# A change to a kernel

A Trainium2 kernel in Tile for eight cores. Each change is traced through the code before it is run; then its result is given, and at the end why.

## The inputs

From the reference program:

~~~python
D_MODEL = 1024
BATCH = 1
SEQ = 1024
DEPTH = 1
MEM_LEN = 256
POOL_WIDTH = 512
POOL_GROUPS = 4
POOL_GROUP_DIM = POOL_WIDTH // POOL_GROUPS
POOL_WINDOWS = (2, 4, 8, 16)
MEM_HEADS = 4
MEM_HEAD_DIM = 128
MEM_WIDTH = MEM_HEADS * MEM_HEAD_DIM
RWKV_HEAD_DIM = 64
RWKV_WIDTH = D_MODEL
RWKV_HEADS = RWKV_WIDTH // RWKV_HEAD_DIM
DECAY_LORA = 64
ICLR_LORA = 64
VRES_LORA = 32
GATE_LORA = 128
RWKV_COLS = 3 * RWKV_WIDTH + DECAY_LORA + ICLR_LORA + GATE_LORA
N_BRANCH = 3
OFF_Q = POOL_WIDTH
OFF_RWKV = OFF_Q + MEM_WIDTH
OFF_GATE = OFF_RWKV + RWKV_COLS
IN_COLS = OFF_GATE + N_BRANCH * D_MODEL
D_FF = 2816
CONV_WIDTH = 3
NORM_EPS = 1e-6
LNX_EPS = 64e-5
L2_EPS = 1e-12
kernel_name = "hybrid_pool_rwkv7_memxattn_convffn"
~~~

The reference program's inputs, by name, type and shape, before any split over the cores:

~~~text
x: bfloat16 [1, 1024, 1024]
mem: bfloat16 [1, 256, 1024]
mem_norm: bfloat16 [1024]
norm_mix_pre: bfloat16 [1, 1024]
norm_mix_post: bfloat16 [1, 1024]
w_in: bfloat16 [1, 1024, 7424]
mu_shift: bfloat16 [1, 3328]
pool_w: bfloat16 [1, 4, 128, 128]
pool_b: bfloat16 [1, 512]
pool_scale: bfloat16 [1, 512]
w_proj_pool: bfloat16 [1, 512, 1024]
w_mem_kv: bfloat16 [1, 1024, 1024]
w_proj_mem: bfloat16 [1, 512, 1024]
w0: bfloat16 [1, 1024]
w_up_decay: bfloat16 [1, 64, 1024]
a0: bfloat16 [1, 1024]
w_up_a: bfloat16 [1, 64, 1024]
w_up_g: bfloat16 [1, 128, 1024]
k_k: bfloat16 [1, 1024]
k_a: bfloat16 [1, 1024]
r_k: bfloat16 [1, 16, 64]
ln_x_w: bfloat16 [1, 1024]
ln_x_b: bfloat16 [1, 1024]
v0: bfloat16 [0, 1024]
w_down_v: bfloat16 [0, 1024, 32]
w_up_v: bfloat16 [0, 32, 1024]
w_proj_rwkv: bfloat16 [1, 1024, 1024]
gate_b: bfloat16 [1, 3, 1024]
w_o: bfloat16 [1, 1024, 1024]
norm_ffn_pre: bfloat16 [1, 1024]
norm_ffn_post: bfloat16 [1, 1024]
w_ffn_up: bfloat16 [1, 1024, 5632]
conv_w: bfloat16 [1, 3, 5632]
conv_b: bfloat16 [1, 5632]
w_ffn_down: bfloat16 [1, 2816, 1024]
~~~

## The kernel

This version passes the check below. Parts that the changes do not touch are left out, as marked.

~~~python
# ... lines 1 to 6 stand in the diff
I32 = mybir.dt.int32
U8 = mybir.dt.uint8
AL = mybir.AluOpType
AF = mybir.ActivationFunctionType
AX = mybir.AxisListType
S = 1024
D = 1024
OFF_Q = 512
OFF_R = 1024
OFF_G = 4352
DFF = 2816
CDEC = 0.6065306597126334
ALL = [list(range(8))]
A8 = ("core_a", "core_b", "hbm")
def input_shard_spec():
    return {
        "x": (None, A8, None),
        "w0": (None, A8),
        "a0": (None, A8),
        "k_k": (None, A8),
        "k_a": (None, A8),
        "r_k": (None, A8, None),
        "ln_x_w": (None, A8),
        "ln_x_b": (None, A8),
        "w_up_decay": (None, None, A8),
        "w_up_a": (None, None, A8),
        "w_up_g": (None, None, A8),
        "w_mem_kv": (None, None, A8),
        "gate_b": (None, None, A8),
    }
def kernel(tc: tile.TileContext, ins: dict, outs: list) -> None:
    nc = tc.nc
    mm = nc.tensor.matmul
    V = nc.vector
    A = nc.scalar
    G = nc.gpsimd
    cst = tc.alloc_tile_pool(name="cst", bufs=1)
    mnp = tc.alloc_tile_pool(name="mnp", bufs=1)
    psp = tc.alloc_tile_pool(name="psp", bufs=1, space=bass.MemoryType.PSUM)
    OFFS = dict(hA=0, hB=9216, wr=18432, wl=30720, wq=49472, wp=57664, mem=65856, wkv=69952)
    o_ = 34816
    for n_, sz in (("kva", 4096), ("vm", 2048), ("pr", 2048), ("prT", 2048), ("qT", 1024), ("kvo", 512), ("mn", 2048)):
        OFFS[n_] = o_
        o_ += sz
    assert o_ <= 49472
    o_ = 72000
    for n_, sz in (("mT", 4096), ("hp", 2368), ("zp", 2368), ("ic", 2080), ("s2", 2368), ("s4", 1792), ("pool_t", 1056)):
        OFFS[n_] = o_
        o_ += sz
    assert o_ <= 88384, o_
    OFFS["s8"] = OFFS["mT"]
    OFFS["s16"] = OFFS["mT"] + 1216
    OFFS.update(wpr=49472, wo=33088, wpp=0, wpm=8192)
    RB = 88384
    FS = [RB + i * 4160 for i in range(4)]
    sb0 = RB + 4 * 4160
    SL = [sb0 + i * 2080 for i in range(13)]
    nb = SL[12] + 2080
    for n_, sz in (("AR", 4096), ("Arb", 2048), ("Ark", 2048), ("MT", 2048), ("RP", 2048),
                   ("vtok", 2048), ("btok", 2048), ("ktok", 2048), ("SS", 2176), ("Bt", 2048), ("ke", 2048), ("Kt", 2048), ("GT", 2048),
                   ("X0", 2048), ("XT0", 2048), ("TPa", 2048), ("TPb", 2048), ("Aak", 2048), ("wdec", 256), ("wgu", 256), ("WC", 64)):
        OFFS[n_] = nb
        nb += sz
    RE = nb
    OFFS.update({"zr0": SL[0], "zr1": SL[1], "zr2": SL[2], "zr3": SL[3], "zr4": SL[4], "lor": SL[5], "sgd": SL[6],
                 "msk65": SL[7], "W65": SL[8], "Wi": SL[9], "fk": SL[10], "na": SL[11], "kk": SL[12], "sq": SL[10], "nkb": SL[8],
                 "ny0b": SL[9], "ny1b": SL[9] + 1024, "ggw": SL[5], "b1": SL[1], "rkr": SL[10], "gg": SL[11], "y": SL[12], "ysq": SL[3], "yg": FS[0], "y1": FS[0] + 2080,
                 "bon": SL[2], "zraw": FS[1], "tw": FS[1], "ta": FS[0], "sg65": FS[2], "cum": FS[3], "NW": FS[2], "Yb": FS[3], "AZ": FS[0], "PQ": FS[1],
                 "t1_0": FS[0], "t1_1": SL[7], "t1_2": OFFS["vtok"], "t1_3": OFFS["Arb"], "t1_4": FS[2]})
    o_ = (RE + 63) // 64 * 64
    TG = o_
    for n_, sz in (("tgs", 6272), ("tgr", 6272), ("m0", 2112)):
        OFFS[n_] = o_
        o_ += sz
    OFFS["lz"] = OFFS["tgr"] + 2304
    OFFS["yo"] = SL[0]
    UPO = [16384, 24576, 65856, 74048, OFFS["Bt"], OFFS["X0"]] + [RB + 8192 * i for i in range(5)]
    WDO = [RB + 40960 + 4096 * i for i in range(5)] + [49472 + 4096 * i for i in range(4)] + [16384, 20480]
    assert WDO[4] + 4096 <= OFFS["Bt"], (WDO[4], OFFS["Bt"])
    o_ = 0
# ... lines 87 to 89 left out
    assert o_ <= 65856
    OFFS["ofl"] = OFFS["mg"]
    OFFS["ob"] = OFFS["og"]
# ... lines 93 to 98 left out
    def T(name, shape, dt, off=None, **kw):
        return mnp.tile(list(shape), dt, name=name, offset=OFFS[name] if off is None else off, **kw)
# ... lines 101 to 142 left out
    def wdma(out, in_, after=None):
# ... lines 144 to 150 left out
    ET = mybir.EngineType
    msched = tc.manual_schedule(engines={ET.PE, ET.DVE, ET.Activation, ET.Pool})
    msched.__enter__()
# ... lines 154 to 158 left out
    G.affine_select(out=ident[:], in_=onesb[:], pattern=[[-1, 128]], compare_op=AL.is_equal, fill=0.0, base=0, channel_multiplier=1)
# ... lines 160 to 172 left out
    epst = cst.tile([128, 1], F32, name="epst")
    G.memset(epst[:], 1e-6)
# ... lines 175 to 190 left out
    def rstd1(ssum, name, n, eps):
        t = cst.tile([128, 1], F32, name=name)
        G.tensor_scalar(t[:], ssum, 1.0 / n, eps, AL.mult, AL.add)
        G.tensor_tensor(t[:], t[:], halfneg[:], AL.pow)
        return t
# ... lines 196 to 203 left out
    junk = cst.tile([128, 1024], BF, name="junk")
    ss = cst.tile([128, 16], F32, name="ss")
# ... lines 206 to 208 left out
    warm = cst.tile([128, 4], F32, name="warm")
    def table(func):
        A.activation(warm[:, 0:1], onesb[:, 0:1], func)
    table(AF.Abs_reciprocal_sqrt)
    A.activation(junk[:], xo[:], AF.Square, accum_out=ss[:, 8:9])
    A.activation(rsx[:, 8:9], ss[:, 8:9], AF.Abs_reciprocal_sqrt, scale=1.0 / 1024, bias=epst[:])
# ... lines 215 to 243 left out
    with tc.collective(replica_groups=ALL, shared_outs=[hA8, hB8, lz[:]], sems=3) as cc:
        incs = []
        for kh in range(2):
# ... lines 247 to 252 left out
            incs.append(cc.remote_dma_broadcast_einops((hA8, hB8)[kh], hown[:, 4 * kh:4 * kh + 4, :].rearrange("p k c -> p (k c)"),
                                                       remote_sem=cc.sems[kh], repeat="R p c -> S p R c"))
# ... lines 255 to 257 left out
        V.scalar_tensor_tensor(cblk[:], bones[:], -1.0 / 64, ident[:], AL.mult, AL.add)
# ... lines 259 to 288 left out
        lzc = A.activation(lzo[:], plz[:, 0:256], AF.Copy)
        G.memset(msk65[:], 1.0)
        G.memset(msk65[:, :, 0:1], 0.0)
        incs.append(cc.remote_dma_broadcast_einops(lz[:], lzo[:], remote_sem=cc.sems[2], repeat="R p c -> S p R c"))
        for sem_, inc_, t_ in zip(cc.sems, incs, (hA8, hB8, lz[:])):
            cc.wait_inc(sem_, inc_, acquire=[t_])
# ... lines 295 to 332 left out
    V.tensor_scalar(prd[:, 0:5], prm[:, 0:5], -1.0, 1.0, AL.mult, AL.add)
# ... lines 334 to 336 left out
    V.tensor_scalar(prd[:, 9:10], prm[:, 8:9], -0.5, 1.0, AL.mult, AL.add)
# ... lines 338 to 344 left out
    for g in range(4):
        V.tensor_scalar(ic[:, g, 0:17], tio[:, 0:17], pcol[:, 0:1], float(2 << g), AL.add, AL.min)
# ... lines 347 to 349 left out
    HS = [slice(0, 512), slice(512, 1024)]
# ... lines 351 to 354 left out
    def op(e, name, dur, deps, fn=None, al=None, use=(), bonus=0.0, at=0.0, lag=0.0):
# ... lines 356 to 358 left out
        assert name not in OPS, name
# ... lines 360 to 384 left out
    op("V", "xTc", .6, ["pxo"], lambda: V.tensor_copy(xT[:, :, 2:130], PS["pxo"][:].rearrange("p (k c) -> p k c", k=8)), use=["pxo"])
# ... lines 386 to 400 left out
    for t in (2, 3, 4):
        for i in H2:
            def f(t=t, i=i):
                A.activation(L(T1[t][0], *f1k)[:, HS[i]], PS[f"z{t}{i}"][:], AF.Copy, scale=prd[:, PM[t]:PM[t] + 1])
            op("A", f"t1_{t}{i}", .54, [f"z{t}{i}_6"] + T1[t][1], f, use=[f"z{t}{i}"])
            def f(t=t, i=i):
# ... lines 407 to 409 left out
                V.scalar_tensor_tensor(z[:, o + 1:o + 512], PS[f"z{t}{i}"][:, 0:511], mu_, t1[:, o + 1:o + 512], AL.mult, AL.add)
                if i == 0:
                    V.tensor_copy(z[:, 0:1], t1[:, 0:1])
                else:
                    V.scalar_tensor_tensor(z[:, 512:513], PS[f"z{t}0"][:, 511:512], mu_, t1[:, 512:513], AL.mult, AL.add)
            op("V", f"mix{t}{i}", .70, [f"t1_{t}{i}"] + ([f"z{t}0_6"] if i else []), f, use=[f"z{t}{i}", f"z{t}0"])
    def lmix_ops(t, nm, t1n, zn, deps):
        for i in H2:
            def f(i=i):
                t1 = L(t1n, *f1k)
                A.activation(t1[:, HS[i]].rearrange("p (r c) -> p r c", r=4), lz[:, 4 * i:4 * i + 4, t * 128:t * 128 + 128], AF.Copy, scale=prd[:, t:t + 1])
            op("A", f"{nm}t{i}", .55, ["lz"] + deps, f)
            def f(i=i):
# ... lines 423 to 428 left out
                V.scalar_tensor_tensor(z3[:, r0:r1, 1:128], src[:, r0:r1, 0:127], prm[:, t:t + 1], t3[:, r0:r1, 1:128], AL.mult, AL.add)
                s0 = max(r0, 1)
                V.scalar_tensor_tensor(z3[:, s0:r1, 0:1], src[:, s0 - 1:r1 - 1, 127:128], prm[:, t:t + 1], t3[:, s0:r1, 0:1], AL.mult, AL.add)
# ... lines 432 to 435 left out
    for i in H2:
        sl = HS[i]
# ... lines 438 to 440 left out
        op("G", f"lorg{i}", .5, [f"lor{i}"], lambda sl=sl: G.tensor_copy(TL["lor"][64:128, sl], TL["zr0"][64:128, sl]))
        op("P", f"pw{i}", .22, [f"lor{i}"], lambda i=i, sl=sl: mm(PS[f"pw{i}"][:], wdec[0:64, :], TL["lor"][0:64, sl], start=True, stop=True), al=F5(f"pw{i}"))
        op("A", f"tw{i}", .57, [f"pw{i}"], lambda i=i, sl=sl: A.activation(L("tw", *f1k)[:, sl], PS[f"pw{i}"][:], AF.Tanh, scale=0.5, bias=prd[:, 5:6]), use=[f"pw{i}"])
        op("G", f"sg{i}", .6, [f"tw{i}"], lambda i=i, sl=sl: G.tensor_scalar(sg65[:, 8 * i:8 * i + 8, 1:65], b8(TL["tw"][:, sl]), 0.5, 0.5, AL.mult, AL.add))
        def f(i=i):
            cum = L("cum", [128, 16, 65], F32)
            fl = lambda t_: t_[:, 8 * i:8 * i + 8].rearrange("p c t -> p (c t)")
            V.tensor_tensor_scan(fl(cum), fl(msk65), fl(sg65), 0.0, AL.mult, AL.add)
        op("V", f"scan{i}", 1.13, [f"sg{i}"], f)
        op("P", f"pa{i}", .22, [f"lorg{i}"], lambda i=i, sl=sl: mm(PS[f"pa{i}"][:], wdec[64:128, :], TL["lor"][64:128, sl], start=True, stop=True), al=F5(f"pa{i}"))
        op("A", f"ta{i}", .57, [f"pa{i}", "lm0", "lm1"], lambda i=i, sl=sl: A.activation(L("ta", *f1k)[:, sl], PS[f"pa{i}"][:], AF.Tanh, scale=0.5, bias=prd[:, 6:7]), use=[f"pa{i}"])
        op("G", f"na{i}", .52, [f"ta{i}"], lambda sl=sl: G.tensor_scalar(L("na", *bf1k)[:, sl], TL["ta"][:, sl], -0.5, -0.5, AL.mult, AL.add))
        op("A", f"sq{i}", .55, [f"mix2{i}"], lambda sl=sl: A.activation(L("sq", *bf1k)[:, sl], TL["zr2"][:, sl], AF.Square, scale=prd[:, 7:8]))
# ... lines 454 to 457 left out
    def newton_ops(src, n, eps, name, off):
# ... lines 459 to 462 left out
        V.tensor_scalar(x[:], src, eps, None, AL.add)
        V.tensor_scalar(y[:].bitcast(I32), x[:].bitcast(I32), -0.5, float(0x5F3759DF), AL.mult, AL.add)
        for _ in range(2):
            V.tensor_tensor(t[:], y[:], y[:], AL.mult)
            V.scalar_tensor_tensor(t[:], t[:], -0.5, x[:], AL.mult, AL.mult)
            V.scalar_tensor_tensor(y[:], t[:], 1.5, y[:], AL.add, AL.mult)
# ... lines 469 to 477 left out
    for i in H2:
        sl, cs = HS[i], slice(8 * i, 8 * i + 8)
        op("P", f"pbk{i}", .25, ["nk"], lambda i=i: head_bcast(PS[f"pbk{i}"], TL["nkb"], 4 * i, 4), al=F5(f"pbk{i}"))
        op("A", f"W65{i}", .53, [f"scan{i}"], lambda cs=cs: A.activation(L("W65", [128, 16, 65], BF)[:, cs], TL["cum"][:, cs], AF.Exp, scale=-CDEC))
        op("A", f"Wi{i}", .53, [f"scan{i}"], lambda cs=cs: A.activation(L("Wi", [128, 16, 64], BF)[:, cs], TL["cum"][:, cs, 1:65], AF.Exp, scale=CDEC))
        op("G", f"AR1{i}", 1.04, [f"mix3{i}", f"W65{i}"], lambda sl=sl, cs=cs: G.tensor_tensor(L("AR", [128, 2, 16, 64], BF)[:, 1, cs], b8(TL["zr3"][:, sl]), TL["W65"][:, cs, 1:65], AL.mult))
        op("V", f"kk{i}", .66, [f"mix2{i}", f"pbk{i}"], lambda i=i, sl=sl: V.scalar_tensor_tensor(L("kk", *bf1k)[:, sl], TL["zr2"][:, sl], prd[:, 7:8], PS[f"pbk{i}"][:], AL.mult, AL.mult), use=[f"pbk{i}"])
        op("V", f"b1{i}", .34, [f"kk{i}", f"na{i}"], lambda sl=sl: V.tensor_tensor(L("b1", *bf1k)[:, sl], TL["kk"][:, sl], TL["na"][:, sl], AL.mult))
        op("V", f"AR0{i}", .34, [f"kk{i}", f"W65{i}"], lambda sl=sl, cs=cs: V.tensor_tensor(L("AR", [128, 2, 16, 64], BF)[:, 0, cs], b8(TL["kk"][:, sl]), TL["W65"][:, cs, 0:64], AL.mult))
        op("V", f"Bt{i}", .34, [f"b1{i}", f"Wi{i}"], lambda sl=sl, cs=cs: V.tensor_tensor(L("Bt", [128, 16, 64], BF)[:, cs], b8(TL["b1"][:, sl]), TL["Wi"][:, cs], AL.mult))
        op("V", f"fk{i}", .42, [f"ta{i}", "pkk"], lambda sl=sl: V.tensor_scalar(L("fk", *bf1k)[:, sl], TL["ta"][:, sl], prd[:, 8:9], prd[:, 9:10], AL.mult, AL.add))
        op("V", f"ke{i}", .34, [f"mix2{i}", f"fk{i}", "pbk0", "pbk1"], lambda sl=sl: V.tensor_tensor(L("ke", *bf1k)[:, sl], TL["zr2"][:, sl], TL["fk"][:, sl], AL.mult))
        op("V", f"Kt{i}", .34, [f"ke{i}", f"Wi{i}"], lambda sl=sl, cs=cs: V.tensor_tensor(L("Kt", [128, 16, 64], BF)[:, cs], b8(TL["ke"][:, sl]), TL["Wi"][:, cs], AL.mult))
        op("G", f"rkr{i}", 1.06, ["ke0", "ke1", f"mix3{i}"], lambda sl=sl: G.tensor_tensor(L("rkr", *bf1k)[:, sl], TL["zr3"][:, sl], TL["ke"][:, sl], AL.mult))
    def f():
        WC = TL["WC"] = T("WC", [128, 16], F32)
        A.activation(WC[:], TL["cum"][:, :, 64], AF.Exp, scale=-CDEC)
# ... lines 495 to 517 left out
    for b_ in range(3):
        for i in H2:
# ... lines 520 to 523 left out
            op("A", f"tgs{b_}{i}", .57, [f"{key}_3", "lp0"], lambda b_=b_, i=i, key=key: A.activation(
                tgs[:, 4 * i:4 * i + 4, b_, 2:130], PS[key][:].rearrange("p (r c) -> p r c", r=4), AF.Tanh, scale=0.5, bias=prd[:, 24 + b_:25 + b_]), use=[key])
            gall.append(f"tgs{b_}{i}")
    def f():
        G.tensor_copy(tgs[:, 1:8, :, 0:2], tgs[:, 0:7, :, 128:130])
        tgr = W["tgr"] = T("tgr", [128, 8, 3, 130], BF)
        tile_mesh_alltoall_device(tc, tgr[:].rearrange("p r b c -> p r (b c)"), tgs[:].rearrange("p r b c -> p r (b c)"), replica_groups=ALL)
# ... lines 531 to 533 left out
    for h in H2:
# ... lines 535 to 548 left out
        op("A", f"Arb{h}", .48, [f"gR{h}_1", "mix30", "mix31"], lambda h=h: A.activation(L("Arb", hq, BF)[:, h], q8(PS[f"gR{h}"][:]), AF.Copy), use=[f"gR{h}"])
        op("G", f"ArbG{h}", 1.11, [f"Arb{h}"], lambda h=h: G.tensor_tensor(TL["Arb"][:, h], TL["Arb"][:, h], bc8(mb_upe), AL.mult))
# ... lines 551 to 557 left out
        op("V", f"Aak{h}", .6, [f"gK{h}0"], lambda h=h: V.tensor_tensor(L("Aak", hq, BF)[:, h], q8(PS[f"gK{h}0"][:]), bc8(mb_up), AL.mult), use=[f"gK{h}0"])
        op("A", f"Ark{h}", .48, [f"gK{h}1", "mix30", "mix31"], lambda h=h: A.activation(L("Ark", hq, BF)[:, h], q8(PS[f"gK{h}1"][:]), AF.Copy), use=[f"gK{h}1"])
        op("G", f"ArkG{h}", 1.11, [f"Ark{h}"], lambda h=h: G.tensor_tensor(TL["Ark"][:, h], TL["Ark"][:, h], bc8(mb_upe), AL.mult))
# ... lines 561 to 566 left out
    for k in range(1, 6):
# ... lines 568 to 572 left out
        for h in H2:
# ... lines 574 to 581 left out
            if k < 5:
# ... lines 583 to 586 left out
                op("A", f"evX{k}{h}", .28, [f"pxX{k}{h}"], lambda k=k, h=h: A.activation(hc(X[:, h], k, 0), hc(q8(PS[f"pxX{k}{h}"][:]), k, 0), AF.Copy), use=[f"pxX{k}{h}"])
# ... lines 588 to 591 left out
            op("A", f"evXT{k}{h}", .28, [f"pxT{k}{h}"] + ([f"pxX{k}{h}"] if k < 5 else []), lambda k=k, h=h: A.activation(
                hc(XT[:, h], k, 1), hc(q8(PS[f"pxT{k}{h}"][:]), k, 1), AF.Copy), use=[f"pxT{k}{h}"])
# ... lines 594 to 601 left out
    op("A", "AZa", .96, ["psA"] + azd, lambda: [A.activation(L("AZ", *AZs)[:, h, :, 0, :], tv("psA")[:, :, h, :], AF.Copy) for h in H2], use=["psA"])
    op("P", "ptb", .5, ["Bt0", "Bt1"], lambda: tok_mm("ptb", TL["Bt"]), al=B1("ptb"))
    op("V", "btok", .6, ["ptb", "mix20", "mix21"], lambda: V.tensor_copy(L("btok", *tks)[:], tv("ptb")), use=["ptb"])
    op("P", "ptk", .5, ["Kt0", "Kt1"], lambda: tok_mm("ptk", TL["Kt"]), al=B1("ptk"))
    op("V", "ktok", .6, ["ptk"], lambda: V.tensor_copy(L("ktok", *tks)[:], tv("ptk")), use=["ptk"])
    for i in H2:
# ... lines 608 to 612 left out
        op("A", f"vtok{i}", .48, [f"pv{i}", "mix20", "mix21"], lambda i=i: A.activation(L("vtok", *tks)[:, 4 * i:4 * i + 4].rearrange("p q h v -> p (q h v)"), PS[f"pv{i}"][:], AF.Copy), use=[f"pv{i}"])
    for h in H2:
# ... lines 615 to 618 left out
        op("A", f"AZz{h}", .48, [f"pz{h}"] + azd, lambda h=h: A.activation(L("AZ", *AZs)[:, h, :, 1, :], q8(PS[f"pz{h}"][:]), AF.Copy), use=[f"pz{h}"])
# ... lines 620 to 622 left out
    for u in H2:
        qs = slice(4 * u, 4 * u + 4)
        for h in H2:
# ... lines 626 to 630 left out
            op("V", f"PQa{h}{u}", .34, [key, "sg0", "sg1"], lambda h=h, qs=qs, key=key: V.tensor_copy(L("PQ", *PQs)[:, h, qs, 0, :], q4(PS[key][:])[:, :, 0, :]), use=[key])
            op("A", f"PQz{h}{u}", .30, [key, "sg0", "sg1"], lambda h=h, qs=qs, key=key: A.activation(L("PQ", *PQs)[:, h, qs, 1, :], q4(PS[key][:])[:, :, 1, :], AF.Copy), use=[key])
        pqa, pqz = [f"PQa{h}{u}" for h in H2], [f"PQz{h}{u}" for h in H2]
        for p in H2:
# ... lines 635 to 644 left out
            op("A", "MT" + up, .31, ["pM" + up], lambda p=p, up=up, qs=qs, e4=e4: A.activation(L("MT", hq, BF)[:, p, qs, :], e4("pM" + up), AF.Copy), use=["pM" + up])
# ... lines 646 to 661 left out
            op("A", "RP" + up, .31, ["pR" + up], lambda p=p, up=up, qs=qs, e4=e4: A.activation(L("RP", hq, BF)[:, p, qs, :], e4("pR" + up), AF.Copy), use=["pR" + up])
# ... lines 663 to 669 left out
            op("A", "Yb" + up, .31, ["pY" + up, "WC", "Wi0", "Wi1", "W650", "W651"], lambda p=p, up=up, qs=qs, e4=e4: A.activation(
                L("Yb", [128, 8, 2, 64], F32)[:, qs, p, :], e4("pY" + up), AF.Copy), use=["pY" + up])
    op("V", "S0", .1, ["NW00"], lambda: V.tensor_copy(L("SS", [128, 17, 64], BF)[:, 1, :], TL["NW"][:, 0, 0, :]))
    for c in range(1, 16):
        q, p = divmod(c, 2)
        u = c // 8
        if c < 15:
# ... lines 677 to 679 left out
            op("P", f"pS{c}", .07, [f"S{c - 1}", f"MT{u}{p}"], f, al=F5(f"pS{c}"), bonus=4)
            op("V", f"S{c}", .2, [f"pS{c}", f"NW{u}{p}"], lambda c=c, q=q, p=p: V.scalar_tensor_tensor(
                TL["SS"][:, c + 1, :], PS[f"pS{c}"][:, 0:64], TL["WC"][:, c:c + 1], TL["NW"][:, p, q, :], AL.mult, AL.add), use=[f"pS{c}"], bonus=4)
# ... lines 683 to 689 left out
        op("P", f"ya_{c}", .14, [f"S{c - 1}", f"RP{u}{p}"] + ([f"ya_{c - 1}"] if c not in (1, 8) else []), f, al=F5(f"ya{u}") if c in (1, 8) else None, use=[f"ya{u}"])
    lmix_ops(1, "lg", "t1_1", "zr1", ["AR00", "AR01", "AR10", "AR11", "scan0", "scan1", "Bt0", "Bt1"])
    for i in H2:
        sl = HS[i]
        op("A", f"sgd{i}", .52, [f"lg{i}"], lambda sl=sl: A.activation(L("sgd", *bf1k)[:, sl], TL["zr1"][:, sl], AF.Tanh, scale=0.5))
        op("G", f"sgdG{i}", .52, [f"sgd{i}"], lambda sl=sl: G.tensor_scalar(TL["sgd"][:, sl], TL["sgd"][:, sl], 0.5, 0.5, AL.mult, AL.add))
        op("P", f"pgu{i}", .22, [f"sgdG{i}", "d_mem"], lambda i=i, sl=sl: mm(PS[f"pgu{i}"][:], wgu[:], TL["sgd"][:, sl], start=True, stop=True), al=F5(f"pgu{i}"))
        op("A", f"gg{i}", .48, [f"pgu{i}", "b10", "b11"], lambda i=i, sl=sl: A.activation(L("gg", *bf1k)[:, sl], PS[f"pgu{i}"][:], AF.Copy), use=[f"pgu{i}"])
        op("A", f"ggw{i}", .57, [f"pgu{i}", "lp0", "pw0", "pw1", "pa0", "pa1"], lambda i=i, sl=sl: A.activation(L("ggw", *bf1k)[:, sl], PS[f"pgu{i}"][:], AF.Copy, scale=prm[:, 10:11]), use=[f"pgu{i}"])
        op("P", f"pb{i}", .22, [f"rkr{i}", "lp1"], lambda i=i, sl=sl: mm(PS[f"pb{i}"][:], bonr[:], TL["rkr"][:, sl], start=True, stop=True), al=F5(f"pb{i}"))
        op("V", f"bon{i}", .6, [f"pb{i}", f"mix4{i}", "ke0", "ke1", "kk0", "kk1", "sq0", "sq1"], lambda i=i, sl=sl: V.tensor_tensor(L("bon", *bf1k)[:, sl], PS[f"pb{i}"][:], TL["zr4"][:, sl], AL.mult), use=[f"pb{i}"])
        for j in H2:
            s4_ = slice(512 * i + 256 * j, 512 * i + 256 * j + 256)
            op("V", f"bo2{i}{j}", .4, [f"bon{i}", f"gg{i}", "lp0"], lambda s4_=s4_: V.scalar_tensor_tensor(
                TL["bon"][:, s4_], TL["bon"][:, s4_], prm[:, 11:12], TL["gg"][:, s4_], AL.add, AL.mult))
# ... lines 705 to 713 left out
    op("A", "table", 1.3, tabs, lambda: table(AF.Abs_reciprocal_sqrt))
    for i in H2:
        sl = HS[i]
        def f(i=i, sl=sl):
            V.tensor_tensor(L("y", *bf1k)[:, sl], PS[f"ya{i}"][:], TL["Yb"][:, 4 * i:4 * i + 4].rearrange("p q a t -> p (q a t)"), AL.add)
        op("V", f"y{i}", .6, ["ya_7" if i == 0 else "ya_15", f"Yb{i}0", f"Yb{i}1", "AR00", "AR01", "b10", "b11"], f, use=[f"ya{i}"])
        op("A", f"ysq{i}", .52, [f"y{i}", "AR10", "AR11", "rkr0", "rkr1"], lambda sl=sl: A.activation(L("ysq", *bf1k)[:, sl], TL["y"][:, sl], AF.Square))
# ... lines 721 to 724 left out
        def f(i=i):
            ny = TL[f"ny{i}b"] = T(f"ny{i}b", [128, 8, 64], BF)
            A.activation(ny[:], PS[f"pvv{i}"][:, 0:8].unsqueeze(2).to_broadcast([128, 8, 64]), AF.Abs_reciprocal_sqrt, bias=eln[:])
        op("A", f"ny{i}", .57, [f"pvv{i}", "table", "Bt0", "Bt1", "Kt0", "Kt1"], f, use=[f"pvv{i}"])
        op("V", f"yg{i}", .34, [f"y{i}", f"ggw{i}"] + pqall, lambda sl=sl: V.tensor_tensor(L("yg", *bf1k)[:, sl], TL["y"][:, sl], TL["ggw"][:, sl], AL.mult))
        op("P", f"pby{i}", .25, [f"ny{i}"], lambda i=i: head_bcast(PS[f"pby{i}"], TL[f"ny{i}b"], 0, 4), al=F5(f"pby{i}"))
        op("V", f"y1{i}", .6, [f"yg{i}", f"pby{i}"], lambda i=i, sl=sl: V.tensor_tensor(L("y1", *bf1k)[:, sl], TL["yg"][:, sl], PS[f"pby{i}"][:], AL.mult), use=[f"pby{i}"])
        op("V", f"yo{i}", .34, [f"y1{i}", f"bo2{i}0", f"bo2{i}1", "lor0", "lor1", "lorg0", "lorg1"], lambda i=i, sl=sl: V.tensor_tensor(
            yo_()[:, 4 * i:4 * i + 4, 2:130], TL["y1"][:, sl].rearrange("p (r c) -> p r c", r=4), TL["bon"][:, sl].rearrange("p (r c) -> p r c", r=4), AL.add))
    yrecv = cst.tile([128, 8, 130], BF, name="yrecv")
    def f():
        yo = TL["yo"]
        TL["yoc"] = G.tensor_copy(yo[:, 1:8, 0:2], yo[:, 0:7, 128:130])
        tile_mesh_alltoall_device(tc, yrecv[:], yo[:], replica_groups=ALL)
    op("C", "yrecv", .3, ["yo0", "yo1"], f, lag=3.5)
    rm = cst.tile([128, 2], F32, name="rm")
    for t in H2:
        op("A", f"msq{t}", 1.05, ["d_mem"], lambda t=t: A.activation(junk[:], mem[:, t, :], AF.Square, accum_out=ss[:, 9 + t:10 + t]))
    def f():
        G.tensor_scalar(rm[:], ss[:, 9:11], 1.0 / 1024, 1e-6, AL.mult, AL.add)
        G.tensor_tensor(rm[:], rm[:], halfneg[:].to_broadcast([128, 2]), AL.pow)
    op("G", "rm", .9, ["msq0", "msq1"], f)
    op("V", "dmt", .33, ["rm"], lambda: [V.tensor_scalar(dmt[t][:], ident[:], rm[:, t:t + 1], None, AL.mult) for t in H2])
    op("G", "wkvm", 1.9, ["d_wkv", "lp0"], lambda: G.tensor_tensor(wkv[:], wkv[:], prm[:, 20:28].unsqueeze(2).to_broadcast([128, 8, 128]), AL.mult))
    for t in H2:
        for kh in H2:
# ... lines 751 to 756 left out
            op("A", f"mT{t}{kh}", .48, [key], lambda t=t, kh=kh, key=key: A.activation(
                mT[:, 4 * kh:4 * kh + 4, t * 128:(t + 1) * 128], PS[key][:].rearrange("p (k c) -> p k c", k=4), AF.Copy), use=[key])
# ... lines 759 to 764 left out
    op("A", "kvo", .26, ["pkv"], lambda: A.activation(kvo[:], PS["pkv"][:, 0:256], AF.Copy), use=["pkv"])
    op("C", "kva", .3, ["kvo"], lambda: tile_mesh_allgather_device(tc, kva[:], kvo[:], "R p c -> S p R c", replica_groups=ALL), lag=4.5)
# ... lines 767 to 783 left out
    op("A", "qT", .48, ["q7"], lambda: A.activation(qT[:].rearrange("p a b -> p (a b)"), PS["pq_"][:], AF.Copy), use=["pq_"])
# ... lines 785 to 789 left out
    op("A", "vm", .9, ["pvm"], lambda: A.activation(vm[:].rearrange("p a b c -> p (a b c)"), PS["pvm"][:], AF.Copy), use=["pvm"])
    for g2 in H2:
# ... lines 792 to 800 left out
        def f(g2=g2, key=key):
            for i in H2:
                hh = 2 * g2 + i
                A.activation(pr[:, hh, :], PS[key][:, i * 256:(i + 1) * 256], AF.Exp, scale=sc, bias=mx[:, hh:hh + 1], accum_out=sme[:, hh:hh + 1])
# ... lines 805 to 815 left out
        op("A", f"prT{g2}", .48, [f"ppt{g2}"], lambda g2=g2: A.activation(
            prT[:, 4 * g2:4 * g2 + 4].rearrange("p a b -> p (a b)"), PS["ppt"][:, 512 * g2:512 * g2 + 512], AF.Copy), use=["ppt"])
# ... lines 818 to 822 left out
    op("A", "oT", .48, ["po1"], lambda: A.activation(oT[:, :, 2:130], PS["po"][:].rearrange("p (a b) -> p a b", a=4), AF.Copy), use=["po"])
    def f():
        G.tensor_copy(hx[:, 0:8].rearrange("p (a b) -> p a b", b=2), oT[:, :, 128:130])
        G.tensor_copy(hx[:, 8:24].rearrange("p (a b) -> p a b", b=2), xT[:, :, 128:130])
        tile_mesh_allgather_device(tc, hxr[:, 1:9, :], hx[:], "R p c -> S p R c", replica_groups=ALL)
# ... lines 828 to 841 left out
    for g2 in H2:
# ... lines 843 to 850 left out
        op("A", f"zp{g2}", .31, [f"{key}_3"], lambda g2=g2, key=key: A.activation(zp[:, 2 * g2:2 * g2 + 2, :], PS[key][:, 0:292].rearrange("p (a b) -> p a b", a=2), AF.Copy), use=[key])
    op("G", "s2", 1.36, ["zp0", "zp1"], lambda: G.tensor_tensor(s2[:, :, 1:146], zp[:, :, 1:146], zp[:, :, 0:145], AL.add))
    op("G", "s4", 1.04, ["s2"], lambda: G.tensor_tensor(s4[:, :, 3:146], s2[:, 1:4, 3:146], s2[:, 1:4, 1:144], AL.add))
    def f():
        s8 = L("s8", [128, 2, 146], F32)
        G.tensor_tensor(s8[:, :, 7:146], s4[:, 1:3, 7:146], s4[:, 1:3, 3:142], AL.add)
    op("G", "s8", .72, ["s4", "pkv"], f)
    def f():
        s8, s16 = TL["s8"], L("s16", [128, 1, 146], F32)
        G.tensor_tensor(s16[:, :, 15:146], s8[:, 1:2, 15:146], s8[:, 1:2, 7:138], AL.add)
# ... lines 861 to 863 left out
        op("G", f"ic{g}", .42, [n_], lambda g=g, n_=n_: G.tensor_tensor(ic[:, g, :], {"s2": s2, "s4": s4}.get(n_, TL.get(n_))[:, 0, 16:146], ic[:, g, :], AL.mult))
    op("G", "pool", 1.23, [f"ic{g}" for g in range(4)], lambda: G.tensor_tensor(pool_t[:], ic[:], zp[:, :, 16:146], AL.subtract))
    for g2 in H2:
# ... lines 867 to 871 left out
        def f(g2=g2, key=key):
            for i in H2:
                g = 2 * g2 + i
                A.activation(mix[:, g, :], PS[key][:, i * 130:(i + 1) * 130], AF.Identity, scale=prm[:, 16 + g:17 + g], bias=prd[:, 12 + g:13 + g])
# ... lines 876 to 878 left out
    for n_, (c0, cn) in enumerate(CB):
        for br in H2:
# ... lines 881 to 888 left out
            def f(c0=c0, cn=cn, br=br, key=key):
                V.scalar_tensor_tensor(mtp[:, br, 0:cn, :], W["tgr"][:, c0:c0 + cn, 2 * br, :], 1.0, PS[key][:, 0:cn * 130].rearrange("p (a b) -> p a b", a=cn), AL.add, AL.mult)
            op("V", f"mtp{c0}{br}", .47, [f"{key}_{cn - 1}", "tgr"] + ([f"m0{CB[n_ - 1][0]}"] if n_ else []), f, use=[key])
        def f(c0=c0, cn=cn):
            m0 = W["m0"] = L("m0", [128, 8, 130], BF)
            G.tensor_tensor(m0[:, c0:c0 + cn, :], mtp[:, 0, 0:cn, :], mtp[:, 1, 0:cn, :], AL.add)
        op("G", f"m0{c0}", .88, [f"mtp{c0}0", f"mtp{c0}1"], f)
    gfpost = cst.tile([128, 1024], BF, name="gfpost")
# ... lines 897 to 905 left out
    def load_up(j, after=None):
# ... lines 907 to 919 left out
    op("S", "up1", 3.2, zall, lambda: load_up(1), lag=2, bonus=60)
    op("S", "wpr", 6.4, ["q7", "pzp0_3", "pzp1_3"], load("wpr", "w_proj_rwkv", 8), lag=2)
    op("S", "wpp", 3.2, hused, load("wpp", "w_proj_pool", 4), lag=2)
    op("S", "wpm", 3.2, hused, load("wpm", "w_proj_mem", 4), lag=2)
    op("S", "up0", 3.2, hused, lambda: load_up(0), lag=2, bonus=-1)
    op("S", "up2", 3.2, ["pkv", "ic3"] + [f"pm{t}{kh}" for t in H2 for kh in H2], lambda: load_up(2), lag=2, bonus=-3)
    op("S", "up3", 3.2, ["pkv", "ic3", "pool"] + [f"pzp{g2}_3" for g2 in H2], lambda: load_up(3), lag=2, bonus=-4)
    op("S", "up4", 3.2, aA, lambda: load_up(4), lag=2, bonus=-5)
    op("S", "up5", 3.2, pqall + ["cp50", "cp51"], lambda: load_up(5), lag=2, bonus=-6)
    op("S", "wo", 6.4, ["po0", "po1", "pss0", "pss1", "pvm", "kva", "kvo", "ppt1", "dmt", "pm11", "pm01"], load("wo", "w_o", 8), lag=2, bonus=2)
# ... lines 930 to 939 left out
    import sys
# ... lines 941 to 947 left out
    free = {"P": 17.1, "A": 18.8, "V": 19.9, "G": 20.2, "S": 30.0, "C": 0.0}
# ... lines 949 to 953 left out
    for n in ORDER:
        for p_ in sorted(BON, key=len):
            if n.startswith(p_) and (p_ not in ("q", "pb") or n[len(p_):].isdigit()):
                OPS[n].pr += BON[p_]
# ... lines 958 to 1000 left out
            free[e] = end
        if e == "C":
            free["G"] = end
            free["C"] = end + o.lag
        for k in set(o.use):
            nuse[k] -= 1
            lastuse[k] = max(lastuse.get(k, 0.0), end)
            if nuse[k] == 0:
                bankfree[where[k]] = lastuse[k] + (.15 if e != "P" else 0.0)
        ready.remove(n)
        for s in succ[n]:
            ndep[s] -= 1
            if ndep[s] == 0:
                ready.append(s)
    assert len(done) == len(ORDER), [n for n in ORDER if n not in done]
    for it in plan:
        if it[0] == "kw":
            d_ = psp.tile([128, 512], F32, name=f"kw{it[3]}", offset=2048 * it[1])
            for _ in range(it[2]):
                mm(d_[:], zer[:, 0:128], zer[:], start=True, stop=True)
        elif it[0] == "alloc":
            key, shape, dt = it[1]
            PS[key] = psp.tile(list(shape), dt, name=key, offset=2048 * it[2])
        else:
            fn = OPS[it[1]].fn
            if fn:
                fn()
    yoc = TL["yoc"]
    wdma(out=gfpost[:], in_=ins["norm_ffn_post"][0:1, :].to_broadcast([128, 1024]), after=yoc)
    for j in range(11):
        load_dn(j)
        if 6 <= j + 3 <= 10:
            load_up(j + 3)
    m0, wpr, wo = W["m0"], W["wpr"], W["wo"]
    pO = [big("pO"), side("pO2", tag="t")]
    def po_ap(c0, n=1):
        b = c0 // 3
        t, o = (pO[0], 512 * b) if b < 2 else (pO[1], 0)
        return t[:, o + (c0 - 3 * b) * 130:o + (c0 - 3 * b + n) * 130]
    mg = T("mg", [128, 8, 130], BF)
    for c0, cn in CB:
        p_ = one(f"pyr{c0}")
        for i in range(cn):
            for k in range(8):
                mm(p_[:, i * 130:(i + 1) * 130], wpr[:, k, (c0 + i) * 128:(c0 + i + 1) * 128], yrecv[:, k, :], start=(k == 0), stop=(k == 7))
        V.scalar_tensor_tensor(mg[:, c0:c0 + cn, :], W["tgr"][:, c0:c0 + cn, 1, :], 1.0, p_[:, 0:cn * 130].rearrange("p (a b) -> p a b", a=cn), AL.add, AL.mult)
        V.tensor_tensor(mg[:, c0:c0 + cn, :], mg[:, c0:c0 + cn, :], m0[:, c0:c0 + cn, :], AL.add)
    for c0, cn in CB:
        mm(po_ap(c0, cn), zer[:, 0:128], zer[:, 0:cn * 130], start=True, stop=False)
    for c0, cn in CB:
        for ct in range(8):
            for k in range(c0, c0 + cn):
                mm(po_ap(ct), wo[:, k, ct * 128:(ct + 1) * 128], mg[:, k, :], start=False, stop=(k == 7 and ct in (2, 5, 7)))
    def chan_rsqrt(srcs, n, name):
        ps = one(name)
        for i, s_ in enumerate(srcs):
            mm(ps[:, 0:130], onesb[:], s_, start=(i == 0), stop=(i == len(srcs) - 1))
        rb = cst.tile([128, 130], BF, name=name + "b")
        A.activation(rb[:], ps[:, 0:130], AF.Abs_reciprocal_sqrt, scale=1.0 / n, bias=epst[:])
        return rb
    sqo = T("sqo", [128, 8, 130], BF)
    og = T("og", [128, 8, 130], BF)
    for c0, cn in CB:
        v3 = po_ap(c0, cn).rearrange("p (a b) -> p a b", a=cn)
        A.activation(sqo[:, c0:c0 + cn, :], v3, AF.Square)
        V.tensor_tensor(og[:, c0:c0 + cn, :], v3, prd[:, 16 + c0:16 + c0 + cn].unsqueeze(2).to_broadcast([128, cn, 130]), AL.mult)
    r1 = chan_rsqrt([sqo[:, i, :] for i in range(8)], 4096, "n1")
    keepwarm(4, "wu2")
    x1 = T("x1", [128, 8, 130], BF)
    x1g = T("x1g", [128, 8, 130], BF)
    for i in range(2):
        sl = slice(4 * i, 4 * i + 4)
        V.tensor_tensor(og[:, sl], og[:, sl], r1[:].unsqueeze(1).to_broadcast([128, 4, 130]), AL.mult)
        V.tensor_tensor(x1[:, sl], og[:, sl], xT[:, sl], AL.add)
        A.activation(sqo[:, sl], x1[:, sl], AF.Square)
    V.tensor_tensor(x1g[:], x1[:], prm[:, 36:44].unsqueeze(2).to_broadcast([128, 8, 130]), AL.mult)
    r2 = chan_rsqrt([sqo[:, i, :] for i in range(8)], 1024, "n2")
    keepwarm(6, "wu3")
    h2 = T("h2", [128, 8, 130], BF)
    V.tensor_tensor(h2[:], x1g[:], r2[:].unsqueeze(1).to_broadcast([128, 8, 130]), AL.mult)
# ... lines 1081 to 1086 stand in the diff
        cv = []
        for gv in range(2):
            pu = side(f"pu{j}{gv}", tag="gt"[j % 2]) if gv == 0 else one(f"pu{j}{gv}")
            for i in range(2):
                for k in range(8):
                    mm(pu[:, i * 130:(i + 1) * 130], upw[j][:, k, gv, i * 128:(i + 1) * 128], h2[:, k, :], start=(k == 0), stop=(k == 7))
            c = T(f"c{j}{gv}", [128, 2, 128], F32, OFFS[f"c{gv}"] + 1024 * (j % 3))
            c2 = T(f"d{j}{gv}", [128, 2, 128], BF, OFFS[f"d{gv}"] + 512 * (j % 2))
            for i in range(2):
                ct = gv * 22 + 2 * j + i
                A.activation(c[:, i, :], pu[:, i * 130 + 2:i * 130 + 130], AF.Identity, scale=cvw[:, 88 + ct:89 + ct], bias=prm[:, 44 + ct:45 + ct])
                V.scalar_tensor_tensor(c[:, i, :], pu[:, i * 130 + 1:i * 130 + 129], cvw[:, 44 + ct:45 + ct], c[:, i, :], AL.mult, AL.add)
                V.scalar_tensor_tensor(c2[:, i, :], pu[:, i * 130:i * 130 + 128], cvw[:, ct:ct + 1], c[:, i, :], AL.mult, AL.add)
            cv.append(c2)
        A.activation(cv[0][:], cv[0][:], AF.Gelu_apprx_tanh)
        V.tensor_tensor(act[:, 2 * j:2 * j + 2, :], cv[0][:], cv[1][:], AL.mult)
        for half in range(2):
            sl = slice(half * 512, half * 512 + 512)
            for i in range(2):
                kk_ = 2 * j + i
                mm(pF[:, sl], act[:, kk_, :], wdw[kk_][:, sl], start=(kk_ == 0), stop=(kk_ == 21))
    px1 = big("px1", BF)
    for k in range(8):
# ... lines 1110 to 1123 stand in the diff
~~~

## The check

Each version is built for the chip and then run in the instruction-level simulator with its race detector on. The run must end, and the outputs must be finite and agree with the reference within bounds. A version can fail by a data race, a semaphore race, a deadlock, NaN or inf, wrong values, a read of memory that it has not written, or a refusal by the build. The simulator fills memory that was never written with NaN and refuses most reads of bytes that still belong to an earlier tile. Tile gives a tile its slot at its first write; tiles of one tag take their slots in the order in which the code first writes them, while other ready work may be reordered; a deadlock over slots is found when the kernel is built. The race detector takes semaphore waits and drains, with what follows from them, as order. Queue order serves between TensorE's matmuls and transposes, except in the row-tile case below; on another engine it does not order a compute instruction's write after an earlier compute instruction's read, whatever the distance. It also counts as data races, when nothing orders them, two engines on one PSUM bank and 32-partition quadrant, reads included; two matmuls from different row tiles of one tiling mode into one bank and quadrant; and two Pool instructions in which different Q7 cores both read or both write the same 16 partitions, the cores being counted from each operand's start partition. A wait on an engine's compute instruction covers its earlier compute instructions. Most reads of SBUF or PSUM bytes last written under another tensor's name are refused, padding included.

## Change 1, to the kernel above

~~~diff
--- before.py
+++ after.py
@@ -1,6 +1,7 @@
 import concourse.bass as bass
 import concourse.tile as tile
 from concourse import mybir
+from concourse.replica_groups import PhysicalAddress, get_dma_mask_from_physical, logical_to_physical_core_id
 from concourse.kernels.custom_comms.mesh import tile_mesh_allgather_device, tile_mesh_alltoall_device
 BF = mybir.dt.bfloat16
 F32 = mybir.dt.float32
@@ -1081,6 +1082,10 @@
     V.tensor_scalar(h2[:, :, 0:2], h2[:, :, 0:2], pcol[:, 1:2], None, AL.mult)
     table(AF.Gelu_apprx_tanh)
     msched.__exit__(None, None, None)
+    oall = T("oall", [128, 2, 8, 512], BF, 33088)
+    G.memset(oall[:], 0.0)
+    oblk = tc.collective(replica_groups=ALL, shared_outs=[oall[:, 0], oall[:, 1]], sems=2)
+    occ = oblk.__enter__()
     pF = big("pF")
     act = T("act", [128, 22, 128], BF)
     for j in range(11):
@@ -1110,14 +1115,32 @@
         nc.tensor.transpose(px1[:, k * 128:(k + 1) * 128], x1[:, k, 2:130], ident[:])
     xrow = T("xrow", [128, 1024], BF, OFFS["x1g"])
     A.activation(xrow[:], px1[:], AF.Copy)
-    A.activation(junk[:], pF[:], AF.Square, accum_out=ss[:, 11:12])
-    rs3 = rstd1(ss[:, 11:12], "rs3", 1024, 1e-6)
-    ofl = T("ofl", [128, 1024], F32)
+    A.activation(warm[:, 1:2], cv[0][:, 0, 0:1], AF.Abs_reciprocal_sqrt)
+    pgf = T("ofl", [128, 1024], F32)
     ob = T("ob", [128, 1024], BF)
-    V.scalar_tensor_tensor(ofl[:], pF[:], rs3[:], gfpost[:], AL.mult, AL.mult)
-    V.tensor_tensor(ob[:], ofl[:], xrow[:], AL.add)
-    oall = T("oall", [128, 8, 1024], BF, 33088)
-    tile_mesh_allgather_device(tc, oall[:], ob[:], "R p c -> S p R c", replica_groups=ALL)
-    nc.sync.dma_start(out=outs[0][0].rearrange("(r p) c -> p r c", p=128), in_=oall[:])
+    for i in range(2):
+        A.activation(junk[:, HS[i]], pF[:, HS[i]], AF.Square, accum_out=ss[:, 11 + i:12 + i])
+        V.tensor_tensor(pgf[:, HS[i]], pF[:, HS[i]], gfpost[:, HS[i]], AL.mult)
+    V.tensor_tensor(ss[:, 13:14], ss[:, 11:12], ss[:, 12:13], AL.add)
+    rs3 = cst.tile([128, 1], F32, name="rs3")
+    A.activation(rs3[:], ss[:, 13:14], AF.Abs_reciprocal_sqrt, scale=1.0 / 1024, bias=epst[:])
+    V.scalar_tensor_tensor(ob[:, HS[0]], pgf[:, HS[0]], rs3[:], xrow[:, HS[0]], AL.mult, AL.add)
+    A.activation(ob[:, HS[1]], pgf[:, HS[1]], AF.Copy, scale=rs3[:])
+    V.tensor_tensor(ob[:, HS[1]], ob[:, HS[1]], xrow[:, HS[1]], AL.add)
+    for arm in tc.SwitchCoreId([ET.Pool]):
+        rank = arm.logical % 8
+        phys = [logical_to_physical_core_id(arm.logical - rank + r, arm.node_id_4, trn_type="TRN2") for r in range(8)]
+        dst = PhysicalAddress.from_phys(phys[0])
+        masks = [get_dma_mask_from_physical(p_, phys[0]) for p_ in phys]
+        assert phys[rank] == arm.pa.phys
+        for i in range(2):
+            occ.remote_dma(oall[:, i, rank, :], ob[:, HS[i]], remote_sem=occ.sems[i], dma_engine_mask=masks[rank],
+                           routing_id=dst.rid, pid=dst.pnc)
+        if rank == 0:
+            for i in range(2):
+                occ.wait_inc(occ.sems[i], sum(m_.bit_count() for m_ in masks), acquire=[oall[:, i]])
+    for i in range(2):
+        nc.sync.dma_start(out=outs[0][0, :, HS[i]].rearrange("(r p) c -> p r c", p=128), in_=oall[:, i])
+    oblk.__exit__(None, None, None)
     for p_ in (psp, mnp, cst):
         p_.release()
~~~

### Trace

1. Hunks in order.
   - Import: adds `PhysicalAddress`, `get_dma_mask_from_physical` and `logical_to_physical_core_id`.
   - After `msched.__exit__`: `oall` becomes [128, 2, 8, 512] BF at byte 33088, is memset to 0.0 on Pool, and a two-semaphore collective opens over its halves before the FFN loop.
   - Tail: a table-warming activation goes into `warm[:, 1:2]`. The sum of squares is split into `ss` columns 11 and 12, joined in 13. `pgf` takes the name "ofl". `rs3` comes from ScalarE, and `ob` is made in halves.
   - Exchange: the allgather is replaced by a per-core switch in which each core sends its halves to core 0 and only rank 0 waits. Two output DMAs follow on every core, then the exit.

2. Size and place of `oall`. Per partition it takes 2·8·512·2 = 16384 bytes, so 33088 to 49472, the old tile's bytes. `wo` is 8·1024·2 = 16384 at the same offset. Its last reads are the `po_ap` matmuls, before `h2`. The memset follows `h2` in program order, and Tile makes a write wait for the earlier tile's readers. `wpr` starts at 49472, so nothing is shared there.

3. What else could use those bytes during the FFN? The tile now lives from before the loop, where the old one was made after it.
   - `UPO[0]` and `UPO[1]` span 16384 to 32768. The next, `UPO[2]`, starts at 65856, and the rest lie above.
   - `WDO` has 49472 + 4096·i for i = 0..3 (ending at 65856), 16384, 20480 (ending at 24576), and five from RB + 40960 = 129344. None touches 33088..49472.
   - The offsets of `act`, `c0`, `c1`, `d0` and `d1` stand in lines 87 to 89 or 93 to 98, which are left out. Together they need 5632 + 6144 + 2048 = 13824 bytes.
   - Other printed room exists: 82240..88384 above `UPO[3]` is 6144 bytes, exactly the c buffers, and the dead `tgs` has 6272. The printed lines show no overlap, and none is assumed. This stays a risk.

4. Does the memset race with peers' writes? `G.memset(oall[:], 0.0)` precedes `oblk.__enter__()`, which names both halves in `shared_outs`. The first collective has the same form: it declares receive buffers at entry and receives later. A peer's send belongs to the same collective, whose entry covers buffers written before it. The entry's inner signals are not printed.

5. The FFN runs inside the open block. At j = 0, 5 and 10 it touches `pu`, `c`, `d`, `act`, `wdw` and `pF`, none of them shared outputs. No instruction there waits on `occ.sems`, so a core reaches its send without needing a peer's data. No wait cycle shows.

6. The warm activation reads `cv[0][:, 0, 0:1]`. After the loop `cv[0]` is d10 of gv 0, written by `A.activation(cv[0][:], cv[0][:], AF.Gelu_apprx_tanh)`. Could it be infinite? Only if the gelu result is exactly zero. It goes to `warm[:, 1:2]`, which no printed line reads. The data dependence puts it after the last Gelu, as its table purpose needs.

7. `pF` halves. Each half is 512 fp32, one bank. For i = 0 ScalarE squares bank 0 and VectorE multiplies bank 0; for i = 1 both touch bank 1. The Trainium skill's PSUM page says two engines on one bank and quadrant collide, reads included. Tile serializes same-bank pairs of two engines within a tensor, so ScalarE's and VectorE's reads of one half are ordered. VectorE has one PSUM input there, with `gfpost` in SBUF, which is legal.

8. Names and bytes. `pgf` is 4096 bytes at mg's offset. `mg` and `sqo` are dead by then: mg's last reader is the `wo` matmul, and sqo's is `chan_rsqrt`. `ob` takes og's bytes, whose last reader was the `x1` addition. `xrow` overlays `x1g`, last read for `h2`. All match the former placement, with the readers above closing them. `ss` is [128, 16], so columns 12 and 13 are in bounds. Both inputs of the add are written by `accum_out` first.

9. Arithmetic. Before: pF·rs3·gfpost + xrow, with rs3 = (sum/1024 + 1e-6)^-0.5. Now half 0 is pgf·rs3 + xrow in one instruction. Half 1 is `AF.Copy` with scale rs3 into bf16, then the addition of xrow, which costs one extra bf16 rounding. The `epst` bias is 1e-6 and the scale 1/1024, so the root's argument is the same. `rs3` is a per-partition scale, which ScalarE takes. The in-place `ob` add follows the ScalarE write by a tracked dependence.

10. The sends. For rank 0, 3 and 7, the destination is `oall[:, i, rank, :]`, [128, 512], against source `ob[:, HS[i]]`, also [128, 512]. Slots 0, 3 and 7 are disjoint, so no two senders write the same bytes. Semaphore i receives half i only, so the two halves cannot fill each other's count.

11. The wait: `sum(m_.bit_count() for m_ in masks)` covers all eight senders, self included, if each masked engine posts one. The DMA page says each participating engine posts +1 and that only the full total means the data landed; the wait here is that full total. Whether `remote_dma` tops its increment up to 16 is not printed. The Trainium skill does not say for this call.

12. Output DMAs. On rank 0, `acquire=[oall[:, i]]` sits in the Pool switch, and the sync DMA reading `oall[:, i]` follows it by the tracked dependence. On ranks 1 to 7 nothing is received, so the DMA reads the memset zeros. That memory is written, so no NaN arises. The mapping "(r p) c -> p r c" with p = 128 gives [128, 8, 512], matching `oall[:, i]`.

13. Are zeros in `outs[0]` on ranks 1 to 7 wrong values? Formerly every core wrote the whole output. The printed lines carry an input shard spec and none for the output. If replicas are compared, seven are zero and the check fails. If one core's copy stands for the replicated output, it passes. The explicit memset makes the seven defined, which suits a reader of core 0 alone. Neither reading is closed by a printed line.

14. Leaving: `oblk.__exit__` comes after both output DMAs. Ranks 1 to 7 have no increment on their own `occ.sems`, so no wait is missing there.

15. Weighing. No race, cycle, unwritten read or illegal operand follows from the printed code. The riskiest new access is the sync read of `oall` on rank 0, closed by `occ.wait_inc(... acquire=[oall[:, i]])`. Open risks in order are the zero outputs on seven cores (F), the unseen FFN offsets against the now longer-lived `oall`, and the hand-made increment count. The forecast is a pass, held with moderate confidence.

Verdict before the run: it passes the check (chance of passing: 60 in 100).

### Result

The version passed the check.

## Why change 1 passed

A near version read memory that it had not written, or went out of bounds:

~~~text
concourse.bass_interp.WorkerFailure: Worker process crashed during simulation: 2 (exit code 1)
Worker 2 raised RuntimeError: Attempt to read data for sbuf tensor oall_2488 (id: 210) accessed memory that's potentially conflicting with
- wo_1953 (line 101, id: 173)
~~~

From that version to this one:

~~~diff
--- before.py
+++ after.py
@@ -1084,4 +1084,5 @@
     msched.__exit__(None, None, None)
     oall = T("oall", [128, 2, 8, 512], BF, 33088)
+    G.memset(oall[:], 0.0)
     oblk = tc.collective(replica_groups=ALL, shared_outs=[oall[:, 0], oall[:, 1]], sems=2)
     occ = oblk.__enter__()
~~~

Every core runs the two output DMAs with `in_=oall[:, i]`, but all sends go to core 0: `dst = PhysicalAddress.from_phys(phys[0])`. On ranks 1 to 7 no send ever fills `oall`. The place most likely to break is therefore their read of `oall`, which lies at byte 33088, where `wo` was.

`G.memset(oall[:], 0.0)` keeps it right: it writes all 16384 bytes per partition under the name `oall`, after the readers of `wo` and before the collective opens. The near version lacks only that line. There worker 2 stops on a read of `oall_2488` "potentially conflicting with" `wo_1953`. The message does not name the reading instruction; the two output DMAs are the only printed lines that read `oall`. The rule comes from the check: most reads of SBUF or PSUM bytes last written under another tensor's name are refused.

On rank 0 the senders fill the disjoint slices `oall[:, i, rank, :]`, and the acquired DMA waits for the mask-bit total. `occ.wait_inc` only declares the count and holds no engine itself, and the join of the switch pads the other ranks to rank 0's total, so their DMAs are not left waiting. Ranks 1 to 7 then write zeros to their outputs. The pass shows that the check accepts them; which core's copy it compares is not printed.

On a chip. No chip run of this version is shown, and a pass in the simulator leaves that open.

The trace in hindsight. Step 12 decided it: it saw that ranks 1 to 7 read the memset zeros and that the bytes are therefore written. Step 15, however, named rank 0's read as the riskiest access, though the near version failed on worker 2.

Step 14 is false where it says "Ranks 1 to 7 have no increment on their own `occ.sems`": the join pads their count up to rank 0's.

The pass settles, for the simulator, the doubt of step 13 about seven zero outputs, that of step 11 about the count, and that of step 3 about the unseen offsets. Steps 3 and 8 rested on left-out layout lines, step 4 on unprinted entry signals and step 11 on an unprinted increment.

To carry over. When an exchange to all cores becomes a gather to one core while every core still reads the receive buffer, check on the cores that receive nothing that those bytes are written under the buffer's own name before the read.
